# A change to a kernel

A Trainium2 kernel in raw Bass. Each change is traced through the code before it is run; then its result is given, and at the end why.

## The inputs

From the reference program:

~~~python
D_MODEL = 1024
BATCH = 1
SEQ = 256
DEPTH = 2
EPS = 1e-6
GLA_HEADS = 4
GLA_DK = 128
GLA_DV = 256
GLA_GATE_RANK = 16
GLA_GATE_TAU = 16.0
GLA_CHUNK = 64
GLA_PROJ = GLA_HEADS * (2 * GLA_DK + 2 * GLA_DV) + GLA_GATE_RANK
SWA_HEADS = 16
SWA_KV_HEADS = 4
SWA_GROUP = SWA_HEADS // SWA_KV_HEADS
SWA_HEAD_DIM = 64
SWA_WINDOW = 128
SWA_BLOCK = 128
ROT_DIM = SWA_HEAD_DIM // 4
ROPE_THETA = 500000.0
PEER_HEADS = 8
PEER_N_KEYS = 128
PEER_EXPERTS = PEER_N_KEYS * PEER_N_KEYS
PEER_TOPK = 16
PEER_QDIM = 256
PEER_BLOCK = 128
DEPTH_2 = 1
RET_HEADS = 4
RET_DK = 256
RET_DV = 256
RET_CHUNK = 128
MLA_HEADS = 8
MLA_NOPE = 128
MLA_ROPE = 64
MLA_V = 128
MLA_Q_LORA = 384
MLA_KV_LORA = 256
ATTN_BLOCK = 128
ROPE_THETA_2 = 10000.0
N_GROUPS = 4
EXPERTS_PER_GROUP = 8
TOP_K = 2
D_EXPERT = 256
RET_QK_W = RET_HEADS * RET_DK
RET_V_W = RET_HEADS * RET_DV
MLA_V_W = MLA_HEADS * MLA_V
IN_W = sum(SPLITS)
_drawn_inputs = setup_inputs
def setup_inputs(seed=0):
    out = dict(first_inputs(seed))
    for name, value in second_inputs(seed + 1).items():
        if name != "x":
            out[name + "_2"] = value
    return out
def setup_inputs(seed=0):
    import zlib
    import numpy as np
    out = dict(_drawn_inputs(seed))
    spreads = {}
    factors = {'norm_g': 3.077,
     'gla_b_g2': 3.75,
     'gla_norm_g': 5.56,
     'kv_mod_b': 4.792,
     'kv_norm_g': 8.0,
     'swa_sinks': 6.986,
     'norm1_2': 7.397,
     'norm2_2': 4.484,
     'q_norm_2': 8.0,
     'kv_norm_2': 8.0,
     'b_grp_2': 8.0,
     'b_exp_2': 6.089,
     'final_norm_2': 2.844}
    for name, (base, spread) in spreads.items():
        noise = np.random.default_rng([zlib.crc32(name.encode()), seed]).standard_normal(out[name].shape)
        drawn = base * np.exp(spread * noise) if base else spread * noise
        out[name] = __import__('jax').numpy.asarray(drawn.astype(out[name].dtype))
    for name, factor in factors.items():
        out[name] = (out[name] * factor).astype(out[name].dtype)
    return out
~~~

## The kernel

This version passes the check below. Parts that the changes do not touch are left out, as marked.

~~~python
from contextlib import ExitStack
import numpy as np
import concourse.bass as bass
from concourse import mybir
F32 = mybir.dt.float32
F32R = mybir.dt.float32r
I32 = mybir.dt.int32
U32 = mybir.dt.uint32
ALU = mybir.AluOpType
ACT = mybir.ActivationFunctionType
AX = mybir.AxisListType
P = 128
D = 1024
T = 256
DC = D // P
TT = T // P
# ... lines 17 to 20 left out
SH, SKV, SHD = 16, 4, 64
PH, NK, TOPK = 8, 128, 16
# ... lines 23 to 26 left out
NE = NG * EG
HG = 4
NEG = -1.0e30
# ... lines 30 to 40 stand in the diff
V_FIRST = 16
N_V = NK
V_ROWS = 3 * NK // 2
# ... lines 44 to 49 left out
MODS_DOWN = ((56, 88), (104, 136))
MODS_UP = (((40, 56), (88, 104)), ((136, 152),))
UP_ROWS = 16
UP_FROM = tuple(NK - 2 * UP_ROWS * len(segs) for segs in MODS_UP)
UP_DONE = tuple(UP_ROWS * sum(len(segs) for segs in MODS_UP[:l]) for l in range(3))
MODS_MOE = (152, 160)
BLOCKS = TT * 2
STEPS = NE + BLOCKS - 1
# ... lines 58 to 60 left out
SPLIT = [(name, k) for name, first, last in
# ... lines 62 to 75 left out
N_SLOTS = sum(n for _, n in STREAM)
# ... lines 77 to 85 left out
def offsets(table):
    at, out = 0, {}
# ... lines 88 to 109 left out
def shape_constants():
# ... lines 111 to 115 left out
    c["iota"] = np.tile(r, (P, 1))
# ... lines 117 to 154 left out
        for jb, lo in ((0, 0), (1, P)):
# ... lines 156 to 158 left out
    c["slots"] = np.tile(np.arange(BLOCKS * P), (P, 1))
# ... lines 160 to 163 left out
def block_program(nc, stream, vecs, xin, pos, wg2, subk, consts, consts_g, consts_s, consts2, consts_e, out):
    ctx = ExitStack()
    with ctx:
        def sb(name, shape, dt=F32):
            return ctx.enter_context(nc.sbuf_tensor(name, shape, dt))
        ring_all = sb("ring", [P, RING, CH])
        ring = [ring_all[:, i, :] for i in range(RING)]
        xT = sb("xT", [P, DC, T])
        hT = sb("hT", [P, DC, T])
        modv = sb("modv", [P, 160])
# ... lines 174 to 180 left out
        rs = sb("rs", [P, T])
        mean = sb("mean", [P, 4, T])
        route = mean[:, 0:3, :]
# ... lines 184 to 192 stand in the diff
        ARENA = NK * T
        N_LOADS = 5
        ROUTE_TILE = 56
        arena_at = nc.sbuf_base
        arena = sb("arena", [P, ARENA])
        def rounded(name, at, n):
            return nc.alloc_sbuf_tensor_at(name, [P, n], F32R, offset=arena_at + 4 * at)[:, :]
        bank = [ctx.enter_context(nc.psum_tensor(f"bank{i}", [P, 512], F32)) for i in range(8)]
        root = bank[6][:, T:2 * T]
        def V(name):
            return vec[:, VO[name][0]:VO[name][1]]
        def C(name):
            return cst[:, CO[name][0]:CO[name][1]]
        ident, ones, iota = C("ident"), C("ones"), C("iota")
        one_col = C("cols")[:, 4:5]
# ... lines 208 to 219 left out
        def sem(name):
            if name not in sems:
                sems[name] = ctx.enter_context(nc.semaphore(name))
            return sems[name]
        counts = {}
        def signal(name):
            counts[name] = counts.get(name, 0) + 1
            return sem(name)
        def signalled(name):
            return counts[name]
# ... lines 230 to 239 left out
        def head_rows(h, heads):
            per = heads // DC
# ... lines 242 to 245 left out
        ring_free = sem("ring_free")
        up_landed = [sem(f"up_landed{i}") for i in range(2)]
# ... lines 248 to 305 left out
        W = arena[:, 0:NK * T].rearrange("p (i t) -> p i t", i=NK)
# ... lines 307 to 365 left out
        E.upto, E.before = rope_c[:, 0:NE], rope_c[:, NE:2 * NE]
# ... lines 367 to 371 left out
        E.row = rope_s[:, 180:180 + STEPS]
        E.steps = rs[:, 0:5 * 36].bitcast(I32).rearrange("p (r s) -> p r s", r=5)
        UP_ROW, DOWN_ROW, BLOCK_NO, SLOT_AT, GATE_AT = range(5)
        E.slots = mean[:, 1:4, :].rearrange("p a t -> p (a t)")[:, CEO["slots"][0]:CEO["slots"][1]]
# ... lines 376 to 378 left out
        E.first = rounded("e_first", 18 * CH, CH).rearrange("p (a s) -> p a s", a=2)
        E.sort = rounded("e_sort", 19 * CH, CH).rearrange("p (a s) -> p a s", a=2)
        E.back = a_parts[:, :, :, :].rearrange("p x a t -> p (x a) t")
# ... lines 382 to 409 left out
        def v_used(sp, n, c, it=0):
# ... lines 411 to 426 left out
        def mod_parts(seg):
            if seg == MODS_GLA:
                return [arena[:, 2 * CH + i * P:2 * CH + (i + 1) * P] for i in range(24)]
            if seg == MODS_MOE:
                return [arena[:, ARENA - 3 * CH + i * P:ARENA - 3 * CH + (i + 1) * P] for i in range(8)]
            return [hT[:, 4 + i, 0:P] for i in range(4)]
        def first_buffer(i):
            return arena[:, 5 * CH + (i % 2) * CH:5 * CH + (i % 2 + 1) * CH]
        def first_part(i):
            return arena[:, 7 * CH + i * P:7 * CH + (i + 1) * P]
# ... lines 437 to 443 stand in the diff
            def slots(it, lo, hi):
                for k in range(lo, hi):
                    s = (at + k) % RING
                    sp.wait_ge(ring_free, it * RING + (at + k + 1))
                    sp.dma_start(ring[s][:, :], stream[it * RING + (main_row(at) + k)]).then_inc(landed[s], 16)
# ... lines 449 to 468 stand in the diff
                if RING <= i < RING + FIRST_MODS:
                    m = i - RING
                    if m in DIRECT_MODS:
                        sp.wait_ge(sem("first_direct"), DIRECT_MODS.index(m) + 1)
                    else:
                        sp.wait_ge(sem("first_product"), SUMMED_MODS.index(m) + 1)
# ... lines 475 to 477 left out
            def loads(first, last):
                whole = (last - first) // RING
                row = main_row(first)
                with sp.Fori(0, whole) as r:
                    for s in range(RING):
                        slot_ = (first + s) % RING
# ... lines 484 to 487 left out
            def mod_load(seg, m):
                j = mod_number(m)
                if m >= seg[0] + 2:
                    sp.wait_ge(sem("mod_made"), j - 1)
                sp.dma_start(mod_buffers(seg)[j % 2], stream[mod_row(m)]).then_inc(mod_landed[j % 2], 16)
            def loads_with_mods(first, last, seg, m, at):
                for i in range(first, last):
                    load(i)
                    for _ in range(at.count(i)):
                        mod_load(seg, m)
                        m += 1
                return m
# ... lines 500 to 514 stand in the diff
                for c in range(V_FIRST, V_FIRST + DRING):
                    if c % DRING < DRING - RING:
                        sp.wait_ge(sem(f"{n}_gated"), RING * (c % DRING + 1))
                    else:
                        v_used(sp, n, c - DRING)
                    v_load(c)
# ... lines 521 to 537 left out
            at = [8, 10, 14, gla + 1] + [gla + 2 + 3 * i // 2 for i in range(14)] + [gla + 27] * 6
# ... lines 539 to 570 left out
            row = step_row(UP_ROW, 1)
            for u in (2, 3):
                up_load(u, bass.ds(row, 4))
            row = step_row(UP_ROW, 2)
# ... lines 575 to 579 left out
            for p in range(3, STEPS):
                row = step_row(UP_ROW, p)
# ... lines 582 to 584 left out
                row = step_row(DOWN_ROW, p - 1)
# ... lines 586 to 589 left out
            row = step_row(DOWN_ROW, STEPS - 1)
# ... lines 591 to 817 left out
        def peer_pe(pe, l):
# ... lines 819 to 822 left out
            for a in range(TT):
                for h in range(PH):
# ... lines 825 to 829 left out
                    for half in range(2):
                        mm = pe.matmul(t[:, half * NK:(half + 1) * NK], R.q[:, 2 * h + half, a * P:(a + 1) * P],
                                       R.subk[:, half, :], start=True, stop=True)
# ... lines 833 to 835 left out
            up_pe(pe, l, 0, ROUTE_TILE)
            pe.wait_ge(sem(f"{n}_picked"), TT)
            for a in range(TT):
# ... lines 839 to 881 stand in the diff
                        w = w_parts[half % HALVES]
                        for q in range(4):
                            ws = slice(q * P, (q + 1) * P)
                            for i, (wp, hp) in enumerate(((0, 0), (0, 1), (1, 0))):
                                mm = pe.matmul(bank[k][:, 0:T], w[:, wp, ws], h_parts[:, hp, 4 * j + q, :],
                                               start=(j == 0 and q == 0 and i == 0),
                                               stop=(j == 1 and q == 3 and i == 2))
                                if j == 0 and q == 0 and i == 0:
                                    mm.then_inc(ring_free, 1)
                        mm.then_inc(sem(f"{n}_half_free"), 1)
                    if rows is not None and k % 2:
                        i = k // 2
                        pe.wait_ge(sem("up_made"), it * 2 + (UP_DONE[l] + UP_ROWS * rows + i + 1))
                        column(pe, bank[7][:, bass.ds(it * 2 + (UP_ROWS * rows + i), 1)], up_part(i)).then_inc(sem("up_column"), 1)
# ... lines 896 to 901 stand in the diff
                          start=False, stop=False, skip_group_check=True)
            with pe.Fori(0, NK // 16) as it:
                for k in range(16):
                    for e in range(2):
                        half = 2 * k + e
                        pe.wait_ge(sem(f"{n}_low"), it * 32 + (2 * NK + half + 1))
# ... lines 908 to 940 left out
        def attention_pe(pe, n, heads, vcols, vtok):
            def turned(h):
# ... lines 943 to 1345 left out
        def peer_act(act, l):
            n = f"p{l}"
            evict_split(act, evictions(act, f"peer{l}_q", f"{n}_q", lambda j: R.q[:, j, :], 16))
            base = MO[f"peer{l}_u"][0]
            def high(i_k, count, landing, table):
                slot_ = (table + i_k) % RING
                act.wait_ge(landed[slot_], landing)
                for j in range(2):
                    half = 2 * i_k + j
# ... lines 1355 to 1363 stand in the diff
                for h in range(PH):
                    copy_act(act, R.s[:, a, 2 * h:2 * h + 2, :], f"{n}_s{a}{h}",
                             lambda t: t[:, 0:2 * NK].rearrange("p (g n) -> p g n", g=2))
# ... lines 1367 to 1400 stand in the diff
                for j in range(2):
                    half = 2 * k + j
                    act.wait_ge(sem(f"{n}_parts_free"), it * 32 + (half + 1))
# ... lines 1404 to 1410 stand in the diff
                               ACT.Copy).then_inc(sem(f"{n}_ahigh"), 1)
            for k in range(16):
                down_high(k)
            with act.Fori(0, NK // 16 - 1) as it:
# ... lines 1415 to 1435 left out
        def attention_copies_act(act, n, heads, split):
            def out(h):
                act.wait_ge(full_sem(f"{n}_o{h}"), filled(f"{n}_o{h}"))
                rows, c = head_rows(h, heads)
# ... lines 1440 to 1463 left out
        def mix_act(act):
# ... lines 1465 to 1486 left out
            at = work.index(next(of for of in work if of[0] == ("gate_r", 0)))
# ... lines 1488 to 1533 left out
            def high(u):
                act.wait_ge(sem(f"v_landed{u % RAWS}"), V_LANDED[0] + 16 * (u // RAWS + 1))
                if u >= PARTED:
                    act.wait_ge(sem("e_half"), u - PARTED + 1)
                for s in (slice(0, 2), slice(2, 4)):
                    act.activation(E.hl[u % PARTED][:, 0, s, :], E.raw[:, u % RAWS, s, :], ACT.Copy).then_inc(sem("e_high"), 1)
# ... lines 1540 to 1635 left out
            dve.tensor_tensor(t, r, r, ALU.mult).then_inc(signal("dve_step"), 1)
            dve.wait_ge(sem("dve_step"), signalled("dve_step"))
            dve.scalar_tensor_tensor(t, t, -0.5, m, ALU.mult, ALU.mult).then_inc(signal("dve_step"), 1)
            dve.wait_ge(sem("dve_step"), signalled("dve_step"))
            dve.scalar_tensor_tensor(r if out is None else out, t, 1.5, r, ALU.add, ALU.mult).then_inc(signal("dve_step"), 1)
            dve.wait_ge(sem("dve_step"), signalled("dve_step"))
# ... lines 1642 to 1654 left out
            dve.tensor_scalar(w, mean[:, 0, :], EPS, None, ALU.mult).then_inc(signal("dve_step"), 1)
            dve.wait_ge(sem("dve_step"), signalled("dve_step"))
# ... lines 1657 to 1664 left out
            dve.wait_ge(sem("dve_step"), signalled("dve_step"))
# ... lines 1666 to 1670 left out
                dve.tensor_copy(h_parts[:, 0, cs, :], src[:, cs, :]).then_inc(signal("dve_step"), 1)
                dve.wait_ge(sem("dve_step"), signalled("dve_step"))
# ... lines 1673 to 1677 left out
            dve.tensor_copy(h_parts[:, 0, 0:4, :], A.o[:, 0:4, :]).then_inc(signal("dve_step"), 1)
            dve.wait_ge(sem("dve_step"), signalled("dve_step"))
# ... lines 1680 to 1705 left out
                dve.tensor_scalar(tmp, r, lim, step, op, ALU.mult).then_inc(signal("dve_step"), 1)
                dve.wait_ge(sem("dve_step"), signalled("dve_step"))
                dve.tensor_tensor(r, r, tmp, ALU.add).then_inc(signal("dve_step"), 1)
                dve.wait_ge(sem("dve_step"), signalled("dve_step"))
            dve.tensor_scalar(r, r, PI_IN, -PI_IN, ALU.min, ALU.max).then_inc(signal("dve_step"), 1)
            dve.wait_ge(sem("dve_step"), signalled("dve_step"))
# ... lines 1712 to 1726 left out
                    dve.tensor_tensor(buf[:, 0:w], buf[:, 0:w], buf[:, w:2 * w], ALU.add).then_inc(signal("dve_step"), 1)
                    dve.wait_ge(sem("dve_step"), signalled("dve_step"))
# ... lines 1729 to 1732 left out
            dve.tensor_tensor(modv[:, 0:FIRST_MODS], t[:, 0:FIRST_MODS], V("mod_b")[:, 0:FIRST_MODS], ALU.add).then_inc(free_sem("mod"), 1)
# ... lines 1734 to 1738 left out
            dve.tensor_tensor(modv[:, at], tile_of(f"mods{g}")[:, 0:8], V("mod_b")[:, at], ALU.add).then_inc(free_sem(f"mods{g}"), 1)
# ... lines 1740 to 1744 left out
            dve.tensor_copy(ang, posi).then_inc(signal("dve_step"), 1)
            dve.wait_ge(sem("dve_step"), signalled("dve_step"))
            dve.tensor_scalar(ang, ang, inv, None, ALU.mult).then_inc(signal("dve_step"), 1)
            dve.wait_ge(sem("dve_step"), signalled("dve_step"))
            dve.tensor_scalar(k.bitcast(I32), ang, 1.0 / TWO_PI, None, ALU.mult).then_inc(signal("dve_step"), 1)
            dve.wait_ge(sem("dve_step"), signalled("dve_step"))
            dve.tensor_copy(kf, k.bitcast(I32)).then_inc(signal("dve_step"), 1)
            dve.wait_ge(sem("dve_step"), signalled("dve_step"))
            for c in (C1, C2, C3):
                dve.scalar_tensor_tensor(ang, kf, -c, ang, ALU.mult, ALU.add).then_inc(signal("dve_step"), 1)
                dve.wait_ge(sem("dve_step"), signalled("dve_step"))
            wrap(dve, ang, kf)
            dve.tensor_scalar(rope_s[:, :], ang, 1.0, None, ALU.mult).then_inc(signal("dve_step"), 1)
            dve.wait_ge(sem("dve_step"), signalled("dve_step"))
            dve.tensor_scalar(rope_c[:, :], ang, TWO_PI / 4, None, ALU.add).then_inc(signal("dve_step"), 1)
            dve.wait_ge(sem("dve_step"), signalled("dve_step"))
# ... lines 1761 to 1763 left out
            dve.tensor_scalar(rope_s[:, :], rope_s[:, :], sign, None, ALU.mult).then_inc(signal("dve_step"), 1)
            dve.wait_ge(sem("dve_step"), signalled("dve_step"))
        def gains_dve(dve, which):
            for i, g, at in which:
                dve.scalar_tensor_tensor(gain[:, i, :], modv[:, at:at + 8], 1.0, V(g), ALU.add, ALU.mult).then_inc(signal("dve_step"), 1)
            dve.wait_ge(sem("dve_step"), signalled("dve_step"))
        def exp_dve(dve, dst, x, tmp, tmp2):
            k = tmp.bitcast(I32)
            dve.tensor_scalar(k, x, 1.0 / LN2, None, ALU.mult).then_inc(signal("dve_step"), 1)
            dve.wait_ge(sem("dve_step"), signalled("dve_step"))
            dve.tensor_copy(tmp2, k).then_inc(signal("dve_step"), 1)
            dve.wait_ge(sem("dve_step"), signalled("dve_step"))
            dve.scalar_tensor_tensor(x, tmp2, -LN2_HI, x, ALU.mult, ALU.add).then_inc(signal("dve_step"), 1)
            dve.wait_ge(sem("dve_step"), signalled("dve_step"))
            dve.scalar_tensor_tensor(x, tmp2, -LN2_LO, x, ALU.mult, ALU.add).then_inc(signal("dve_step"), 1)
            dve.wait_ge(sem("dve_step"), signalled("dve_step"))
            dve.tensor_scalar(k, tmp2, 127.0, None, ALU.add).then_inc(signal("dve_step"), 1)
            dve.wait_ge(sem("dve_step"), signalled("dve_step"))
# ... lines 1782 to 1793 left out
        def gla_dve(dve):
# ... lines 1795 to 1838 left out
            for n in range(NCH - 1):
                for h in range(GH):
# ... lines 1841 to 1845 left out
                    else:
                        ins = dve.scalar_tensor_tensor(new, G.st[:, h, n % 2, :], G.dec[:, h, n:n + 1], t[:, 0:GDV],
# ... lines 1848 to 1852 left out
            for h in range(GH):
                dve.wait_ge(sem("g_sq"), h + 1)
                ins = dve.tensor_tensor(G.o[:, 2 * h:2 * h + 2, :], bank[4 + h][:, :].rearrange("p (e t) -> p e t", e=2),
# ... lines 1856 to 1874 left out
                    dve.tensor_tensor(G.o[:, 2 * h:2 * h + 2, :], G.o[:, 2 * h:2 * h + 2, :],
                                      r[:, h % 2:h % 2 + 1, :].broadcast_to([P, 2, T]), ALU.mult).then_inc(signal("g_y"), 1)
            for g in (3, 4):
# ... lines 1878 to 1910 stand in the diff
            values_p = bank[7][:, TOPK:TOPK + 256].rearrange("p (g k) -> p g k", g=16)
            parts_dve(dve, n, f"{l}b")
            for j in range(2, 16):
                split_lows(dve, f"peer{l}_q", j)
            dve.tensor_copy(iota16, iota[:, 0:TOPK]).then_inc(signal("dve_step"), 1)
            dve.wait_ge(sem("dve_step"), signalled("dve_step"))
            for a in range(TT):
# ... lines 1918 to 2008 left out
                dve.tensor_tensor(w3, w3,
                                            R.sum[:, 8:16].unsqueeze(2).broadcast_to([P, PH, TOPK]), ALU.mult).then_inc(signal(f"{n}_picked"), 1)
                dve.wait_ge(sem(f"{n}_picked"), signalled(f"{n}_picked"))
            for a in range(TT):
                dve.wait_ge(sem("turned"), TT * l + a + 1)
# ... lines 2014 to 2057 stand in the diff
                    dve.wait_ge(sem(f"{n}_high"), it * 32 + (2 * NK + half + 1))
                    w = d_parts[half % DHALVES]
                    dve.tensor_tensor(w[:, 1, :], v_slot(l, k)[:, j * 512:(j + 1) * 512],
                                      w[:, 0, :].bitcast(F32), ALU.subtract).then_inc(sem(f"{n}_low"), 1)
                dve.wait_ge(sem(f"{n}_ahigh"), it * 16 + (k + 1))
                dve.tensor_tensor(a_parts[:, k % 2, 1, :], W[:, bass.ds(it * 16 + k, 1), :].rearrange("p i t -> p (i t)"),
                                  a_parts[:, k % 2, 0, :].bitcast(F32), ALU.subtract).then_inc(sem(f"{n}_gated"), 1)
# ... lines 2065 to 2072 left out
            lo, hi = MODS_DOWN[l]
# ... lines 2074 to 2261 left out
        def moe_dve(dve):
# ... lines 2263 to 2301 left out
            def step(ins):
                ins.then_inc(signal("dve_step"), 1)
                dve.wait_ge(sem("dve_step"), signalled("dve_step"))
# ... lines 2305 to 2372 left out
            def low(u):
                for i, s in enumerate((slice(0, 2), slice(2, 4))):
                    dve.wait_ge(sem("e_high"), 2 * u + i + 1)
                    ins = dve.tensor_tensor(E.hl[u % PARTED][:, 1, s, :], E.raw[:, u % RAWS, s, :],
                                            E.hl[u % PARTED][:, 0, s, :].bitcast(F32), ALU.subtract)
                ins.then_inc(sem("e_low"), 1)
            def hidden(p):
                at = dve.value_load(E.steps[0:1, GATE_AT, p:p + 1], min_val=0, max_val=BLOCKS * NE - 1)
# ... lines 2381 to 2406 left out
            def y_low(c):
                cs = slice(c * P, (c + 1) * P)
                dve.wait_ge(sem("e_yhigh"), c + 1)
                dve.tensor_tensor(E.yp[1][:, :, cs], E.y[:, :, cs], E.yp[0][:, :, cs].bitcast(F32), ALU.subtract).then_inc(sem("e_ylow"), 1)
# ... lines 2411 to 2413 left out
            for c in range(DC):
                if c + 3 < DC:
                    y_low(c + 3)
# ... lines 2417 to 2442 stand in the diff
            c2_b = cact[:, 8:16].unsqueeze(2).broadcast_to([P, DC, P])
            for lo, hi, c in ((0, 2, c_b), (2, 8, c2_b if l else c_b)):
                with pool.Fori(0, hi - lo) as it:
                    for i in range(4):
                        j = j0 + 4 * lo + i
                        mod_pool(pool, seg, i, j, c, it)
        def moe_pool(pool):
            for a in range(TT):
                for h in range(2):
                    tile, ds = f"e_xt{a}{h}", slice(h * 512, (h + 1) * 512)
# ... lines 2453 to 2455 left out
            for u in range(2):
                for i, s in enumerate((slice(0, 2), slice(2, 4))):
                    pool.wait_ge(sem("e_high"), 2 * u + i + 1)
                    ins = pool.tensor_tensor(E.hl[u][:, 1, s, :], E.raw[:, u, s, :], E.hl[u][:, 0, s, :].bitcast(F32), ALU.subtract)
# ... lines 2460 to 2465 left out
            for p in range(1, STEPS):
                at = pool.value_load(E.steps[0:1, SLOT_AT, p:p + 1], min_val=0, max_val=(BLOCKS - 1) * P)
# ... lines 2468 to 2475 left out
        def mod_pool(pool, seg, i, j, c_b, it=None):
            buf, part = mod_buffers(seg)[j % 2], mod_parts(seg)[i % len(mod_parts(seg))]
            b3 = buf.rearrange("p (k n) -> p k n", k=DC)
            step = lambda k: 3 * j + k if it is None else it * 12 + (3 * j + k)
# ... lines 2480 to 2623 left out
~~~

## The check

Each version is built for the chip and then run in the instruction-level simulator with its race detector on. The run must end, and the outputs must be finite and agree with the reference within bounds. A version can fail by a data race, a semaphore race, a deadlock, NaN or inf, wrong values, a read of memory that it has not written, or a refusal by the build. The simulator fills memory that was never written with NaN and refuses most reads of bytes that still belong to an earlier tile. The race detector takes semaphore waits and drains, with what follows from them, as order. Queue order serves between TensorE's matmuls and transposes, except in the row-tile case below; on another engine it does not order a compute instruction's write after an earlier compute instruction's read, whatever the distance. It also counts as data races, when nothing orders them, two engines on one PSUM bank and 32-partition quadrant, reads included; two matmuls from different row tiles of one tiling mode into one bank and quadrant; and two Pool instructions in which different Q7 cores both read or both write the same 16 partitions, the cores being counted from each operand's start partition. A wait on an engine's compute instruction covers its earlier compute instructions. Most reads of SBUF or PSUM bytes last written under another tensor's name are refused, padding included.

## Change 1, to the kernel above

~~~diff
--- before.py
+++ after.py
@@ -30,11 +30,9 @@
 LOW = -3.0e38
 RING = 4
 HALVES = 4
-TURN = 16
-GROUPS = TURN // 4
-SCALED_G = (0, 2)
-PICKED_G = (1, 3)
-RELU_G = 3
+GROUP = 4
+GROUPS = T // GROUP
+TABLE_TILE = NK - GROUPS
 CH = 1024
 DHALVES = 8
 DRING = 8
@@ -184,9 +182,9 @@
         h_parts = sb("h_parts", [P, 2, DC, T], F32R)
         w_all = sb("w_parts", [P, HALVES, 2, CH // 2], F32R)
         w_parts = [w_all[:, i, :, :] for i in range(HALVES)]
-        hot1 = hT[:, :, :].rearrange("p s (k n) -> p (s k) n", k=2)
-        hot2 = h_parts[:, 0, :, :].rearrange("p s (k n) -> p (s k) n", k=2)
         a_parts = sb("a_parts", [P, 2, 2, T], F32R)
+        hot1 = hT[:, 4:8, :].rearrange("p s (k n) -> p (s k) n", k=2)
+        hot2 = a_parts[:, :, :, :].rearrange("p x a t -> p (x a t)").rearrange("p (s n) -> p s n", n=P)
         spare = h_parts[:, :, :, :].rearrange("p a c t -> p (a c t)")
         d_parts = [w_parts[i][:, :, :] for i in range(HALVES)]
         d_parts += [spare[:, i * CH:(i + 1) * CH].rearrange("p (a n) -> p a n", a=2) for i in range(DHALVES - HALVES)]
@@ -437,7 +435,7 @@
         def mod_number(m):
             return m - FIRST_MODS - sum(hi - lo for segs in MODS_UP for lo, hi in segs if m >= hi)
         def up_buffer(i):
-            return hT[:, 4 * i:4 * i + 4, :].rearrange("p c t -> p (c t)")
+            return hT[:, 2 * i:2 * i + 2, :].rearrange("p c t -> p (c t)")
         def up_part(i):
             return rs[:, i * P:(i + 1) * P]
         def up_loads(sp, l):
@@ -449,20 +447,21 @@
             for n, (lo, hi) in enumerate(MODS_UP[l]):
                 at = MO[f"peer{l}_u"][0] + UP_FROM[l] + 2 * UP_ROWS * n
                 row, done = mod_row(lo), UP_DONE[l] + UP_ROWS * n
-                for i in range(2):
-                    if n == 0:
-                        sp.wait_ge(ring_free, at - RING)
-                    if done:
-                        sp.wait_ge(sem("up_made"), done - 1 + i)
-                    sp.dma_start(up_buffer(i), stream[row + 3 * i]).then_inc(up_landed[i], 16)
                 if n == 0:
                     slots(-1, 0, RING)
+                for k in range(4):
+                    r, i = k // 2, k % 2
+                    slots(0, k, k + 1)
+                    if done + r:
+                        sp.wait_ge(sem("up_made" if i else "up_half"), done + r)
+                    sp.dma_start(up_buffer(i), stream[row + 3 * r, :, i * 512:(i + 1) * 512]).then_inc(up_landed[i], 16)
                 with sp.Fori(0, UP_ROWS // 2 - 1) as it:
-                    for i in range(2):
-                        slots(it, 2 * i, 2 * i + 2)
-                        sp.wait_ge(sem("up_made"), it * 2 + (done + i + 1))
-                        sp.dma_start(up_buffer(i), stream[it * 6 + (row + 3 * (i + 2))]).then_inc(up_landed[i], 16)
-                slots(UP_ROWS // 2 - 1, 0, RING)
+                    for k in range(4):
+                        r, i = k // 2, k % 2
+                        slots(it, RING + k, RING + k + 1)
+                        sp.wait_ge(sem("up_made" if i else "up_half"), it * 2 + (done + 2 + r))
+                        sp.dma_start(up_buffer(i), stream[it * 6 + (row + 3 * (2 + r)), :, i * 512:(i + 1) * 512])\
+                          .then_inc(up_landed[i], 16)
         @block.sync
         def _(sp):
             def load(i, row=None):
@@ -500,15 +499,15 @@
             def v_loads(l):
                 n, base, seg = f"p{l}", SO[f"peer{l}_v"][0], MODS_DOWN[l]
                 j0, row0 = mod_number(seg[0]), mod_row(seg[0])
-                def v_load(c):
+                def v_load(c, row=True):
                     sp.dma_start(v_slot(l, c), stream[base + 3 * (c // 2) + c % 2]).then_inc(v_landed(c), 16)
-                    if c % 4 == 3:
+                    if row and c % 4 == 3:
                         mod_load(seg, seg[0] + c // 4)
                 for c in range(RING):
                     sp.wait_ge(sem(f"{n}_low"), 2 * (NK - RING + c + 1))
-                    if c == RING - 1:
-                        sp.wait_ge(sem(f"{n}_table_free"), GROUPS + T // 4)
-                    v_load(c)
+                    v_load(c, False)
+                sp.wait_ge(sem(f"{n}_applied"), GROUPS + 2)
+                mod_load(seg, seg[0])
                 for c in range(RING, V_FIRST):
                     v_used(sp, n, c - RING)
                     v_load(c)
@@ -839,43 +838,37 @@
                 for k in range(3):
                     mm = pe.transpose(bank[4 + a][:, k * P:(k + 1) * P], R.pick[:, a, k, :], ident)
                 mm.then_inc(sem("turned"), 1)
-            if UP_FROM[l] > ROUTE_TILE:
-                up_pe(pe, l, ROUTE_TILE, UP_FROM[l])
+            up_pe(pe, l, ROUTE_TILE, TABLE_TILE)
             if l == 0:
                 pe.sem_inc(sem("up_column"), 2)
-            for i in range(len(MODS_UP[l])):
-                first = UP_FROM[l] + 2 * UP_ROWS * i
-                up_pe(pe, l, first, first + 2 * UP_ROWS, rows=i)
-            pe.sem_inc(sem(f"{n}_hot_free"), GROUPS)
-            pe.sem_inc(sem(f"{n}_table_free"), GROUPS)
-            pe.sem_inc(sem(f"{n}_parts_free"), HALVES)
-            with pe.Fori(0, T // TURN) as it:
-                for k in range(GROUPS):
-                    pe.wait_ge(sem(f"{n}_table_free"), it * GROUPS + (k + 1))
-                    if k == RELU_G:
-                        pe.wait_ge(sem(f"{n}_relu_hot2"), it + 1)
-                    else:
-                        pe.wait_ge(sem(f"{n}_hot2"), it * (GROUPS - 1) + (k + 1))
-                    if k in PICKED_G:
-                        pe.wait_ge(sem(f"{n}_picked_hot"), it * len(PICKED_G) + (PICKED_G.index(k) + 1))
-                    else:
-                        pe.wait_ge(sem(f"{n}_scaled_hot"), it * len(SCALED_G) + (SCALED_G.index(k) + 1))
-                    for s in range(4 * k, 4 * k + 4):
-                        mm = pe.matmul(bank[4 + k][:, (s % 4) * P:(s % 4 + 1) * P], hot2[:, s, :].bitcast(F32),
-                                       hot1[:, s, :], start=True, stop=True)
-                    mm.then_inc(sem(f"{n}_hot_free"), 1)
-            pe.wait_ge(sem(f"{n}_table_free"), GROUPS + T // 4)
-            pe.wait_ge(sem(f"{n}_hot_free"), GROUPS + T // 4)
-            pe.sem_inc(sem(f"{n}_parts_free"), DHALVES - HALVES)
-            pe.wait_ge(sem(f"{n}_gelu"), NK)
+            pe.sem_inc(sem(f"{n}_tabled"), 2)
+            for half in range(2):
+                first = TABLE_TILE + NK // 4 * half
+                up_pe(pe, l, first, first + NK // 4, rows=(first - UP_FROM[l]) // (2 * UP_ROWS) if first >= UP_FROM[l] else None,
+                      tables=GROUPS // 2 * half)
+            pe.sem_inc(sem(f"{n}_parts_free"), DHALVES)
+            pe.wait_ge(sem(f"{n}_applied"), GROUPS + 2)
             down_pe(pe, l)
             pe.wait_ge(sem("mods"), l + 1)
             act_y, dve_y = sem(f"{n}_ysb"), sem(f"{n}_ysb_dve")
             back_pe(pe, n, "kv" if l == 0 else "mid", {0: ((act_y, 1), (dve_y, 1)), 2: ((act_y, 2), (dve_y, 2))})
-        def up_pe(pe, l, first, last, rows=None):
+        def table_pe(pe, n, it, k, first):
+            pe.wait_ge(sem(f"{n}_hots"), it * 4 + (first + k + 1))
+            if k % 2:
+                pe.wait_ge(sem(f"{n}_hot2"), it * 2 + (first // 2 + k // 2 + 1))
+            pe.wait_ge(sem(f"{n}_applied"), it * 4 + (first + k + 1))
+            for s in range(GROUP):
+                slot_ = GROUP * (k % 2) + s
+                mm = pe.matmul(bank[4 + k % 2][:, s * P:(s + 1) * P], hot2[:, slot_, :].bitcast(F32), hot1[:, slot_, :],
+                               start=True, stop=True)
+            mm.then_inc(sem(f"{n}_tabled"), 1)
+        def up_pe(pe, l, first, last, rows=None, tables=None):
             n = f"p{l}"
             with pe.Fori(0, (last - first) // 4) as it:
                 for k in range(4):
+                    if tables is not None:
+                        table_pe(pe, n, it, k, tables)
+                        pe.wait_ge(sem(f"{n}_gated_tile"), it * 4 + (tables + k + 1))
                     for j in range(2):
                         half = 2 * k + j
                         pe.wait_ge(sem(f"{n}_low"), it * 8 + (2 * first + half + 1))
@@ -896,6 +889,8 @@
         def down_pe(pe, l):
             n = f"p{l}"
             for b in range(4, 8):
+                if b == 7:
+                    pe.wait_ge(sem("up_rows"), l + 1)
                 pe.matmul(bank[b][:, 0:384], C("cols")[0:1, 5:6].broadcast_to([1, P]), cst[0:1, 0:384],
                           start=True, stop=False, skip_group_check=True)
                 pe.matmul(bank[b][:, 384:512], C("cols")[0:1, 5:6].broadcast_to([1, P]), cst[0:1, 0:P],
@@ -1355,9 +1350,9 @@
                     act.wait_ge(sem(f"{n}_half_free"), count + (j + 1))
                     act.activation(w_parts[half % HALVES][:, 0, :], ring[slot_][:, j * 512:(j + 1) * 512],
                                    ACT.Copy).then_inc(sem(f"{n}_high"), 1)
-            def gelu(i, k, count):
+            def gelu(i, k, count, out=None):
                 act.wait_ge(sem(f"{n}_half_free"), HALVES + count)
-                act.activation(W[:, i, :], bank[k][:, 0:T], ACT.Gelu).then_inc(sem(f"{n}_gelu"), 1)
+                act.activation(W[:, i, :] if out is None else out, bank[k][:, 0:T], ACT.Gelu).then_inc(sem(f"{n}_gelu"), 1)
             def tile_at(i):
                 return 16 * ((base + i) // RING + 1)
             for a in range(TT):
@@ -1367,34 +1362,26 @@
                     if a == TT - 1 and h in (2, 5):
                         high(h // 3, 2 * (h // 3), tile_at(h // 3), base)
             high(2, 4, tile_at(2), base)
-            for first, last in ((0, ROUTE_TILE), (ROUTE_TILE, NK - 8)):
-                if first:
-                    act.wait_ge(sem(f"{n}_picked"), TT)
-                with act.Fori(first // 8, last // 8) as it:
-                    for k in range(8):
-                        gelu(bass.ds(it * 8 + k, 1), k % 4, it * 16 + 2 * (k + 1))
-                        high((k + 3) % 8, it * 16 + 2 * (k + 3), it * 32 + tile_at(k + 3), base)
+            with act.Fori(0, ROUTE_TILE // 8) as it:
+                for k in range(8):
+                    gelu(bass.ds(it * 8 + k, 1), k % 4, it * 16 + 2 * (k + 1))
+                    high((k + 3) % 8, it * 16 + 2 * (k + 3), it * 32 + tile_at(k + 3), base)
+            act.wait_ge(sem(f"{n}_picked"), TT)
+            for i in range(ROUTE_TILE, TABLE_TILE):
+                gelu(slice(i, i + 1), i % 4, 2 * (i + 1))
+                high((i + 3) % 8, 2 * (i + 3), tile_at(i + 3), base)
+                if i == ROUTE_TILE:
+                    act.wait_ge(sem("turned"), TT * (l + 1))
+                at = TABLE_TILE + 4 * (i - ROUTE_TILE)
+                act.activation(W[:, at:at + 4, :], W[:, 0:4, :], ACT.Copy, scale=0.0, bias=1.0).then_inc(sem(f"{n}_ones"), 1)
+            with act.Fori(TABLE_TILE // 8, NK // 8 - 1) as it:
+                for k in range(8):
+                    gelu(None, k % 4, it * 16 + 2 * (k + 1), bank[k % 4][:, 0:T])
+                    high((k + 3) % 8, it * 16 + 2 * (k + 3), it * 32 + tile_at(k + 3), base)
             for i in range(NK - 8, NK):
-                gelu(slice(i, i + 1), i % 4, 2 * (i + 1))
+                gelu(None, i % 4, 2 * (i + 1), bank[i % 4][:, 0:T])
                 if i + 3 < NK:
                     high((i + 3) % 8, 2 * (i + 3), tile_at(i + 3), base)
-            act.wait_ge(sem("negated"), l + 1)
-            for it in range(T // TURN):
-                for i, k in enumerate(SCALED_G):
-                    act.wait_ge(sem(f"{n}_diff"), it * GROUPS + (k + 1))
-                    part = hot1[:, 4 * k:4 * k + 4, :]
-                    act.activation(part, part, ACT.Abs).then_inc(sem(f"{n}_abs"), 1)
-                    act.wait_ge(sem(f"{n}_abs"), it * len(SCALED_G) + (i + 1))
-                    for s in range(4 * k, 4 * k + 4):
-                        tok = slice(it * TURN + s, it * TURN + s + 1)
-                        ins = act.activation(hot1[:, s, :], hot1[:, s, :], ACT.Relu, scale=mean[:, 3, tok],
-                                             bias=route[:, 2, tok])
-                    ins.then_inc(sem(f"{n}_scaled_hot"), 1)
-                act.wait_ge(sem(f"{n}_diff2"), it + 1)
-                part = hot2[:, 4 * RELU_G:4 * RELU_G + 4, :]
-                act.activation(part, part.bitcast(F32), ACT.Abs).then_inc(sem(f"{n}_abs2"), 1)
-                act.wait_ge(sem(f"{n}_abs2"), it + 1)
-                act.activation(part, part.bitcast(F32), ACT.Relu, scale=-1.0, bias=one_col).then_inc(sem(f"{n}_relu_hot2"), 1)
             def down_high(k, it=0):
                 c = k
                 act.wait_ge(v_landed(c), it * 32 + v_landed_at(l, c))
@@ -1404,7 +1391,9 @@
                     act.activation(d_parts[half % DHALVES][:, 0, :], v_slot(l, c)[:, j * 512:(j + 1) * 512],
                                    ACT.Copy).then_inc(sem(f"{n}_high"), 1)
                 if k == 0:
-                    act.wait_ge(sem(f"{n}_table_free"), GROUPS + T // 4)
+                    act.wait_ge(sem(f"{n}_applied"), GROUPS + 2)
+                if k == 1:
+                    act.wait_ge(sem(f"{n}_gated_tile"), GROUPS + 4)
                 if k >= 2:
                     act.wait_ge(sem(f"{n}_parts_free"), it * 32 + (DHALVES + 2 * (k - 1)))
                 act.activation(a_parts[:, k % 2, 0, :], W[:, bass.ds(it * 16 + k, 1), :].rearrange("p i t -> p (i t)"),
@@ -1878,33 +1867,32 @@
                 mods_dve(dve, g)
             gains_dve(dve, ((1, "ng0b", 32),))
             update_dve(dve, "g_out", mod(16))
-        def up_mods_dve(dve, l):
-            sums = [bank[6][:, i * P:(i + 1) * P] for i in range(2)]
+        def up_row_dve(dve, l, row, done, j, it=0):
             c = cact[:, 8 * l:8 * l + 8]
-            steps = 2 * (DC - 1)
-            for n in range(len(MODS_UP[l])):
-                done = UP_DONE[l] + UP_ROWS * n
-                with dve.Fori(0, UP_ROWS // 2) as it:
-                    for k in range(DC):
-                        for i in range(2):
-                            w = up_buffer(i)[:, k * P:(k + 1) * P]
-                            if k == 0:
-                                dve.wait_ge(up_landed[i], it * 16 + (done * 8 + 16))
-                                dve.tensor_scalar(sums[i], w, c[:, 0:1], None, ALU.mult).then_inc(sem("up_step"), 1)
-                                continue
-                            dve.wait_ge(sem("up_step"), it * steps + (done // 2 * steps + 2 * k - 1 + i))
-                            if k < DC - 1:
-                                dve.scalar_tensor_tensor(sums[i], w, c[:, k:k + 1], sums[i], ALU.mult, ALU.add)\
-                                   .then_inc(sem("up_step"), 1)
-                            else:
-                                dve.wait_ge(sem("up_column"), it * 2 + (done + i + 1))
-                                dve.scalar_tensor_tensor(up_part(i), w, c[:, k:k + 1], sums[i], ALU.mult, ALU.add)\
-                                   .then_inc(sem("up_made"), 1)
+            r = row % 2
+            total = bank[6][:, r * P:(r + 1) * P]
+            at = lambda n, per: it * (2 * per) + ((done + row) * per + n)
+            w = up_buffer(j // 4)[:, j % 4 * P:(j % 4 + 1) * P]
+            if j % 4 == 0:
+                dve.wait_ge(up_landed[j // 4], at(16, 16))
+            if j == 0:
+                dve.tensor_scalar(total, w, c[:, 0:1], None, ALU.mult).then_inc(sem("up_step"), 1)
+                return
+            if j == 4:
+                dve.wait_ge(sem("up_half"), at(1, 1))
+            else:
+                dve.wait_ge(sem("up_step"), at(j if j < 4 else j - 1, 6))
+            if j == 7:
+                dve.wait_ge(sem("up_column"), at(1, 1))
+            out = up_part(r) if j == 7 else total
+            dve.scalar_tensor_tensor(out, w, c[:, j:j + 1], total, ALU.mult, ALU.add)\
+               .then_inc(sem({3: "up_half", 7: "up_made"}.get(j, "up_step")), 1)
+        def up_rows_dve(dve, l):
             dve.wait_ge(sem("up_column"), UP_DONE[l + 1] + 2)
             for n, (lo, hi) in enumerate(MODS_UP[l]):
-                dve.tensor_tensor(modv[:, lo:hi], bank[7][:, UP_ROWS * n:UP_ROWS * (n + 1)], V("mod_b")[:, lo:hi], ALU.add)\
-                   .then_inc(signal("dve_step"), 1)
-            dve.wait_ge(sem("dve_step"), signalled("dve_step"))
+                ins = dve.tensor_tensor(modv[:, lo:hi], bank[7][:, UP_ROWS * n:UP_ROWS * (n + 1)], V("mod_b")[:, lo:hi], ALU.add)
+            ins.then_inc(sem("up_rows"), 1)
+            dve.wait_ge(sem("up_rows"), l + 1)
         def peer_dve(dve, l):
             n = f"p{l}"
             iota16 = bank[7][:, 0:TOPK]
@@ -2014,44 +2002,57 @@
                 dve.tensor_copy(route[:, :, a * P:(a + 1) * P],
                                 bank[4 + a][:, 0:384].rearrange("p (k t) -> p k t", k=3)).then_inc(sem(f"{n}_route"), 1)
             dve.wait_ge(sem(f"{n}_route"), TT)
-            dve.tensor_scalar(mean[:, 3, :], route[:, 2, :], -1.0, None, ALU.mult).then_inc(sem("negated"), 1)
-            up_mods_dve(dve, l)
-            dve.wait_ge(sem(f"{n}_gelu"), NK)
-            def apply_tables(it, k):
-                dve.wait_ge(sem(f"{n}_hot_free"), it * GROUPS + (GROUPS + k + 1))
-                part = W[:, :, bass.ds(it * TURN + 4 * k, 4)]
-                dve.tensor_tensor(part, part, bank[4 + k][:, :].rearrange("p (t i) -> p i t", t=4),
-                                  ALU.mult).then_inc(sem(f"{n}_table_free"), 1)
-            iota_p, gates_p = bank[0][:, 0:P], bank[0][:, P:P + T]
-            dve.tensor_copy(iota_p, iota)
-            dve.tensor_copy(gates_p, route[:, 2, :]).then_inc(signal("dve_step"), 1)
-            dve.wait_ge(sem("dve_step"), signalled("dve_step"))
-            def ones2(it, k):
-                dve.wait_ge(sem(f"{n}_hot_free"), it * GROUPS + (k + 1))
-                dve.tensor_tensor(hot2[:, 4 * k:4 * k + 4, :], iota_p.unsqueeze(1).broadcast_to([P, 4, P]),
-                                  route[:, 1, bass.ds(it * TURN + 4 * k, 4)].unsqueeze(2).broadcast_to([P, 4, P]),
-                                  ALU.is_equal).then_inc(sem(f"{n}_hot2"), 1)
-            def picked(it, k):
-                dve.wait_ge(sem(f"{n}_diff"), it * GROUPS + (k + 1))
-                part = hot1[:, 4 * k:4 * k + 4, :]
-                dve.scalar_tensor_tensor(part, part, 0.0, gates_p[:, bass.ds(it * TURN + 4 * k, 4)].unsqueeze(2)
-                                         .broadcast_to([P, 4, P]), ALU.is_equal, ALU.mult).then_inc(sem(f"{n}_picked_hot"), 1)
-            for k in range(GROUPS):
-                if k != RELU_G:
-                    ones2(0, k)
-            picked(0, 1)
-            with dve.Fori(0, T // TURN - 1) as it:
-                for k in range(GROUPS):
-                    apply_tables(it, k)
-                    if k != RELU_G:
-                        ones2(it + 1, k)
-                    if k == 0:
-                        picked(it, 3)
-                picked(it + 1, 1)
-            for k in range(GROUPS):
-                apply_tables(T // TURN - 1, k)
-                if k == 0:
-                    picked(T // TURN - 1, 3)
+            iota_p = bank[6][:, T:T + P]
+            dve.tensor_copy(iota_p, iota).then_inc(signal("dve_step"), 1)
+            dve.memset(W[:, TABLE_TILE + NK // 4:NK, :], 1.0).then_inc(signal("dve_step"), 1)
+            dve.wait_ge(sem("dve_step"), signalled("dve_step"))
+            dve.sem_inc(sem(f"{n}_applied"), 2)
+            dve.sem_inc(sem(f"{n}_gated_tile"), 4)
+            def row_step(first, it, k, j):
+                if first >= UP_FROM[l] - TABLE_TILE:
+                    i = (first + TABLE_TILE - UP_FROM[l]) // (2 * UP_ROWS)
+                    up_row_dve(dve, l, k // 2, UP_DONE[l] + UP_ROWS * i, 4 * (k % 2) + j, it)
+            def make_hots(first, it, k):
+                dve.wait_ge(sem(f"{n}_tabled"), it * 4 + (first + k + 1))
+                at = it * 16 + GROUP * (first + k)
+                for s in range(GROUP):
+                    ins = dve.tensor_scalar(hot1[:, GROUP * (k % 2) + s, :], iota_p, route[:, 0, bass.ds(at + s, 1)],
+                                            route[:, 2, bass.ds(at + s, 1)], ALU.is_equal, ALU.mult)
+                    row_step(first, it, k, s)
+                if k % 2 == 0:
+                    ins = dve.tensor_tensor(hot2[:, 0:GROUP, :], iota_p.unsqueeze(1).broadcast_to([P, GROUP, P]),
+                                            route[:, 1, bass.ds(at, GROUP)].unsqueeze(2).broadcast_to([P, GROUP, P]), ALU.is_equal)
+                    ins.then_inc(sem(f"{n}_hots"), 1)
+                else:
+                    dve.sem_inc(sem(f"{n}_hots"), 1)
+            def apply_table(first, it, k):
+                dve.wait_ge(sem(f"{n}_tabled"), it * 4 + (first + k + 3))
+                part = W[:, :, bass.ds(it * 16 + GROUP * (first + k), GROUP)]
+                dve.tensor_tensor(part, part, bank[4 + k % 2][:, :].rearrange("p (t i) -> p i t", t=GROUP), ALU.mult)\
+                   .then_inc(sem(f"{n}_applied"), 1)
+            def gate_tile(first, it, k):
+                dve.wait_ge(sem(f"{n}_gelu"), it * 4 + (TABLE_TILE + first + k + 1))
+                part = W[:, bass.ds(it * 4 + (TABLE_TILE + first + k), 1), :].rearrange("p i t -> p (i t)")
+                dve.tensor_tensor(part, part, bank[k % 4][:, 0:T], ALU.mult).then_inc(sem(f"{n}_gated_tile"), 1)
+            for k in range(4):
+                make_hots(0, 0, k)
+                if k == 1:
+                    dve.wait_ge(sem(f"{n}_ones"), TABLE_TILE - ROUTE_TILE)
+                if k >= 1:
+                    apply_table(0, 0, k - 1)
+                if k >= 2:
+                    gate_tile(0, 0, k - 2)
+            for first, turns in ((4, GROUPS // 8 - 1), (GROUPS // 2, GROUPS // 8)):
+                back = 1 if first == 4 else 0
+                with dve.Fori(back, turns + back) as it:
+                    for k in range(4):
+                        make_hots(first - 4 * back, it, k)
+                        apply_table(first - 4 * back, it, k - 1)
+                        gate_tile(first - 4 * back, it, k - 2)
+            apply_table(GROUPS, 0, -1)
+            gate_tile(GROUPS, 0, -2)
+            gate_tile(GROUPS, 0, -1)
+            up_rows_dve(dve, l)
             def down_low(k, it=0):
                 for j in range(2):
                     half = 2 * k + j
@@ -2417,26 +2418,26 @@
                 update_dve(dve, "e_y", mod(112 + 40), (c,))
         def peer_pool(pool, l):
             n, base = f"p{l}", MO[f"peer{l}_u"][0]
-            with pool.Fori(0, NK // 4) as it:
+            def lows(it, k):
+                for j in range(2):
+                    half = 2 * k + j
+                    pool.wait_ge(sem(f"{n}_high"), it * 8 + (half + 1))
+                    w = w_parts[half % HALVES]
+                    pool.tensor_tensor(w[:, 1, :], ring[(base + k) % RING][:, j * 512:(j + 1) * 512],
+                                       w[:, 0, :].bitcast(F32), ALU.subtract).then_inc(sem(f"{n}_low"), 1)
+            with pool.Fori(0, TABLE_TILE // 4) as it:
                 for k in range(4):
-                    for j in range(2):
-                        half = 2 * k + j
-                        pool.wait_ge(sem(f"{n}_high"), it * 8 + (half + 1))
-                        w = w_parts[half % HALVES]
-                        pool.tensor_tensor(w[:, 1, :], ring[(base + k) % RING][:, j * 512:(j + 1) * 512],
-                                           w[:, 0, :].bitcast(F32), ALU.subtract).then_inc(sem(f"{n}_low"), 1)
+                    lows(it, k)
             pool.wait_ge(sem(f"{n}_route"), TT)
-            with pool.Fori(0, T // TURN) as it:
-                for k in range(GROUPS):
-                    pool.wait_ge(sem(f"{n}_hot_free"), it * GROUPS + (k + 1))
-                    pool.tensor_tensor(hot1[:, 4 * k:4 * k + 4, :], iota.unsqueeze(1).broadcast_to([P, 4, P]),
-                                       route[:, 0, bass.ds(it * TURN + 4 * k, 4)].unsqueeze(2).broadcast_to([P, 4, P]),
-                                       ALU.subtract).then_inc(sem(f"{n}_diff"), 1)
-                pool.wait_ge(sem(f"{n}_gelu"), NK)
-                pool.tensor_tensor(hot2[:, 4 * RELU_G:4 * RELU_G + 4, :], iota.unsqueeze(1).broadcast_to([P, 4, P]),
-                                   route[:, 1, bass.ds(it * TURN + 4 * RELU_G, 4)].unsqueeze(2).broadcast_to([P, 4, P]),
-                                   ALU.subtract).then_inc(sem(f"{n}_diff2"), 1)
-            pool.wait_ge(sem(f"{n}_hot_free"), GROUPS + T // 4)
+            with pool.Fori(TABLE_TILE // 4, NK // 4) as it:
+                for k in range(4):
+                    if k % 2:
+                        pool.wait_ge(sem(f"{n}_tabled"), it * 4 + (k + 1 - TABLE_TILE))
+                        pool.tensor_tensor(hot2[:, GROUP:2 * GROUP, :], iota.unsqueeze(1).broadcast_to([P, GROUP, P]),
+                                           route[:, 1, bass.ds(it * 16 + GROUP * (k - TABLE_TILE), GROUP)].unsqueeze(2)
+                                           .broadcast_to([P, GROUP, P]), ALU.is_equal).then_inc(sem(f"{n}_hot2"), 1)
+                    lows(it, k)
+            pool.wait_ge(sem(f"{n}_applied"), GROUPS + 2)
             seg = MODS_DOWN[l]
             first, j0 = (0, 2)[l], mod_number(seg[0])
             c_b = cact[:, 0:8].unsqueeze(2).broadcast_to([P, DC, P])
~~~

### Trace

**Step 1. Hunks in order.**
- Constants: `GROUP = 4`, `GROUPS = 64`, `TABLE_TILE = 64`. TURN, SCALED_G, PICKED_G and RELU_G go.
- Views: hot1 becomes `hT[:, 4:8]` (8 slots of 128). hot2 becomes a view of a_parts (8 slots), so h_parts stays live for the up matmuls.
- up_buffer: 512 columns in `hT[:, 2i:2i+2]`. up_loads brings each row in halves and uses `up_half` and `up_made`.
- v_loads: the first mod load waits on `applied`.
- PE: new table_pe, and up_pe takes `tables`. `tabled`, `hots`, `applied` and `gated_tile` replace `hot_free` and `table_free`.
- ACT: tiles 64 to 127 are gelu'd in place in banks 0 to 3. W tiles 64 to 95 are set to one. The Abs/Relu path goes.
- DVE: up_row_dve, make_hots, apply_table and gate_tile, with iota in bank 6.
- Pool: lows, with odd hot2 groups from tile 64 on.

**Step 2. Do the trip counts agree?** UP_FROM is (64, 96). The two up_pe calls cover tiles 64..95 and 96..127, 8 trips each, with tables 0 and 32. For l=0 rows is 0, then 1. For l=1 it is None, then 0. DVE does groups 0..3 unrolled, then first=4 with `Fori(1, 8)` and first 0, giving 4..31, then first=32 with `Fori(0, 8)`, giving 32..63. The tail adds apply 63 and gates 62 and 63. Pool with it=16, k=1 gives column 256+4·(1-64)=4, which is group 1. The counts match.

**Step 3. Can the new semaphores deadlock?** Let g be the group. PE table g needs hots g+1 and applied g+1, which is apply(g-2) on top of the initial 2. make_hots(g) needs tabled g+1, which is table g-2 on top of the initial 2. Tile 64+g needs gated_tile g+1, so gate(g-4). Iteration g on DVE issues make_hots(g), apply(g-1), gate(g-2).
- At g=0 and 1 the seeds suffice for make_hots; apply(0) also needs table 0, which waits for hots 1 and a seeded `applied`.
- At g=2, make_hots needs table 0, apply(1) needs table 1, and gate(0) needs gelu 65, so tile 64. All were issued on PE before table 2.
- At g=63 the pattern is the same.
- ACT's high(i+3) needs tile i+1 finished, whose table needs make_hots behind gate(g-2), and that gelu is already done.

No cycle appears.

**Step 4. Are banks 0 to 3 safe with in-place gelu?** ACT waits for half_free 4+2(i+1), then rewrites the bank. DVE's gate waits on `gelu`. PE's next use, four tiles later, waits on gated_tile. Banks 4 and 5 are covered by `applied` and `tabled`. These waits are enough.

**Step 5. Who writes W tiles 64..127 before apply(0)?** ACT runs i=56..63 with `at` 64..92, four tiles each, through `ones`. DVE memsets 96..127 and waits on dve_step. apply(0) follows `dve.wait_ge(sem(f"{n}_ones"), 8)`. The old arena contents are released by the picked and turned waits. Every tile is initialised.

**Step 6. Are the views reused safely downstream?** a_parts is first rewritten by down_high(0) after applied 66, so after table 63. The mod parts in hT[4:8] and the first mod load wait for the same value. The last row step reads hT[0:4] in make_hots(63), ahead of apply(63). PE's `sem_inc(parts_free, 8)` is no completion signal, but ACT has already waited for half_free 4+256 in gelu(127), so the up matmuls are over. That early increment is harmless.

**Step 7. Does `hots` cover hot1 for odd groups?** Even groups attach the increment to the tensor_tensor, which follows all four tensor_scalars. Odd groups run `dve.sem_inc(sem(f"{n}_hots"), 1)`. The Trainium skill's PSUM page states that an increment on a sequencer instruction waits only for dispatch of the earlier engine instructions. For l=1, g=1 there is no row step. DVE issues tensor_scalar into hot1 slots 4..7, then the bare increment. PE table 1 waits hots 2, hot2 1 (a Pool instruction) and applied 2 (seeded), then reads hot1 slots 4..7. None of these waits follows from completion of the slot 7 write. If sem_inc is such a sequencer instruction, this is an unordered write and read. How the builder lowers it is not printed, so the step stays likely.

**Step 8. Do apply and gate overlap in W on one engine?** apply(g) reads and writes `W[:, :, 4g:4g+4]`, every tile. gate(g) reads and writes W tile 64+g, every token. They cross. Take iteration g=2: `apply_table(0, 0, 1)` writes W[64, tokens 4..7] and increments `applied`. Next on DVE is `gate_tile(0, 0, 0)`, which reads W[64, 0..255]. Its only wait is gelu 65. gelu 65 follows from tile 64, which needed gated_tile 1 (seeded) and table 0, not apply(1). DVE never waits on `applied`. The Trainium skill's VectorE page says the DRAIN does not make a same-engine read after write safe without a semaphore. The access pair is adjacent and unordered.

**Step 9. Is the reverse direction ordered?** gate(g-2) is followed, in iteration g+1, by apply(g), which writes the tokens 4g.. of tile 64+g-2 that gate(g-2) read. apply(g) waits for table g. Table g follows hots(g), which precedes apply(g-1) and gate(g-2) and so reaches back only to gate(g-3). With row steps in make_hots(g+1), s=1 waits on the up_step of s=0, which covers gate(g-2). For l=1, groups 0..31, `first >= 32` is false, so no row step exists. At g=2 there, gate(0) reads W[64], and apply(2) later writes tokens 8..11 of it, with make_hots(3) waiting only on tabled 4 (table 1). Queue order does not order a write after an earlier read on this engine. The middle trip g=16 is the same. This pair is a data race by the check's stated rule.

**Step 10. Remaining places.** up_half and up_made counts: row done+row has j=3 giving up_half done+row+1, and j=4 waits for that. up_step increases by 6 per row (j=0,1,2,4,5,6), and j=5 waits for 4 of them, matching `j - 1`. The next row's j=0 rewrites the other 128-column sum. up_column is seeded by 2 and read as done+row+1, so it matches. Each gate, apply and row instruction has one PSUM tensor input, which is legal. The landing counts are 16 per half-row on each up_landed, matching `at(16, 16)`.

**Step 11. Weighing.** Waits, counts, banks and initialisation hold, so a deadlock or an unwritten read is unlikely. The crossing of apply_table and gate_tile in W has no DVE self-wait (Steps 8 and 9), and the bare increment for odd hots (Step 7) adds a second unordered pair. Both are unordered accesses to SBUF and need no unlucky schedule for a detector. The forecast is a data race, met in the table phase. The remaining chance of a pass rests on queue order or sem_inc counting for more than stated.

Verdict before the run: it fails with a data race (chance of passing: 12 in 100).

### Result

The version was refused by the build.

~~~text
AssertionError: tensor_tensor on nc.gpsimd: is_equal with in0 dt.float32, in1 dt.float32 and out dt.float32r has no Pool-engine datapath: with a floating-point out the Pool engine runs only pow, or add, subtract and mult on floating-point inputs (neuron-cc: NCC_IBIR766 "the Pool engine only supports pow/add/subtract/mult for float TensorTensor", or NCC_IXCG966 / NCC_IXCG083 when in0 is a 32- or 64-bit integer); use nc.vector.tensor_tensor
  line 2621, in kernel: block_program(nc, *args, out)
  line 2498, in block_program: @block.gpsimd
  line 2503, in _: peer_pool(pool, 0)
  line 2436, in peer_pool: pool.tensor_tensor(hot2[:, GROUP:2 * GROUP, :], iota.unsqueeze(1).broadcast_to([P, GROUP, P]),
~~~

## Trying a fix

The build stops at `peer_pool`'s `pool.tensor_tensor(hot2[:, GROUP:2 * GROUP, :]`: `is_equal` on two float32 inputs with a float32r output, which Pool does not run. The change gave odd hot2 groups to Pool; the old code used `ALU.subtract` there. `lows` subtracts, so no other printed Pool line slips. DVE already compares the even groups, so it can take all of them without an Abs and Relu chain. The PE wait on `hot2` then goes, and `hots` sits on a real instruction for odd groups, which also closes Step 7. Steps 8 and 9 stand behind the refusal. `apply_table` must wait for gate g-2, count 4 + (g-2) + 1 = g+3 of `gated_tile`, and afterwards for its own `applied` count, 2 + g + 1 = g+3.

~~~diff
--- before.py
+++ after.py
@@ -855,6 +855,4 @@
         def table_pe(pe, n, it, k, first):
             pe.wait_ge(sem(f"{n}_hots"), it * 4 + (first + k + 1))
-            if k % 2:
-                pe.wait_ge(sem(f"{n}_hot2"), it * 2 + (first // 2 + k // 2 + 1))
             pe.wait_ge(sem(f"{n}_applied"), it * 4 + (first + k + 1))
             for s in range(GROUP):
@@ -2020,15 +2018,15 @@
                                             route[:, 2, bass.ds(at + s, 1)], ALU.is_equal, ALU.mult)
                     row_step(first, it, k, s)
-                if k % 2 == 0:
-                    ins = dve.tensor_tensor(hot2[:, 0:GROUP, :], iota_p.unsqueeze(1).broadcast_to([P, GROUP, P]),
-                                            route[:, 1, bass.ds(at, GROUP)].unsqueeze(2).broadcast_to([P, GROUP, P]), ALU.is_equal)
-                    ins.then_inc(sem(f"{n}_hots"), 1)
-                else:
-                    dve.sem_inc(sem(f"{n}_hots"), 1)
+                lo = GROUP * (k % 2)
+                ins = dve.tensor_tensor(hot2[:, lo:lo + GROUP, :], iota_p.unsqueeze(1).broadcast_to([P, GROUP, P]),
+                                        route[:, 1, bass.ds(at, GROUP)].unsqueeze(2).broadcast_to([P, GROUP, P]), ALU.is_equal)
+                ins.then_inc(sem(f"{n}_hots"), 1)
             def apply_table(first, it, k):
                 dve.wait_ge(sem(f"{n}_tabled"), it * 4 + (first + k + 3))
+                dve.wait_ge(sem(f"{n}_gated_tile"), it * 4 + (first + k + 3))
                 part = W[:, :, bass.ds(it * 16 + GROUP * (first + k), GROUP)]
                 dve.tensor_tensor(part, part, bank[4 + k % 2][:, :].rearrange("p (t i) -> p i t", t=GROUP), ALU.mult)\
                    .then_inc(sem(f"{n}_applied"), 1)
+                dve.wait_ge(sem(f"{n}_applied"), it * 4 + (first + k + 3))
             def gate_tile(first, it, k):
                 dve.wait_ge(sem(f"{n}_gelu"), it * 4 + (TABLE_TILE + first + k + 1))
@@ -2432,9 +2430,4 @@
             with pool.Fori(TABLE_TILE // 4, NK // 4) as it:
                 for k in range(4):
-                    if k % 2:
-                        pool.wait_ge(sem(f"{n}_tabled"), it * 4 + (k + 1 - TABLE_TILE))
-                        pool.tensor_tensor(hot2[:, GROUP:2 * GROUP, :], iota.unsqueeze(1).broadcast_to([P, GROUP, P]),
-                                           route[:, 1, bass.ds(it * 16 + GROUP * (k - TABLE_TILE), GROUP)].unsqueeze(2)
-                                           .broadcast_to([P, GROUP, P]), ALU.is_equal).then_inc(sem(f"{n}_hot2"), 1)
                     lows(it, k)
             pool.wait_ge(sem(f"{n}_applied"), GROUPS + 2)
~~~

No Pool comparison is left, and every `hots` increment now follows its group's hot1 and hot2 writes. The added waits name increments that DVE has already issued: apply 63 needs 66 of `gated_tile`, which gate 61 supplies, and then 66 of `applied`, its own. They should add no deadlock. The build never reached the simulator, so a hidden fault in the left-out slot loads or in the reuse of hT and a_parts remains the main risk. A pass is somewhat likelier than not. Chance of passing: 64 in 100.

The patched version passed the check.

The run confirms that the refusal is gone and that the added waits deadlock nothing; no chip ran it. The patch cures the fault for the check. It gives up Pool's share of the `hot2` work, which now falls to DVE. The waits in `apply_table` were not tested alone, so the pass does not prove Steps 8 and 9. Pool's wait on `route` no longer guards a read in its second loop and could go.

## Why change 1 failed

What Pool may compute depends on the operation together with the dtypes; the builder's message is the source of that rule. It is applied while `peer_pool(pool, 0)` is traced, before any wait or schedule is tried. Before the change Pool only formed differences of iota and route for the hot buffers. ACT or DVE made one-hots of those, and DVE made the other `hot2` groups by comparison.

On a chip. The build refuses this version, so no program exists and nothing reaches a chip.

The trace in hindsight. No step visited the operation of the new Pool instruction. Step 2 checked only its column index, Step 7 named it as "a Pool instruction", and Step 10 tested operand legality only as "one PSUM tensor input". The removed lines hinted at the limit: Pool had used `ALU.subtract` for both hot buffers.

Step 11 and the verdict named the wrong failure: the race they forecast concerned code that never ran, so Steps 7 to 9 were not put to the test. Step 10 is also inexact where it gives each row instruction one PSUM tensor input: the `tensor_scalar` at `j == 0` has only `w`, a view of `hT` in SBUF, as its tensor input, which is legal too. The patched version orders those pairs. Its `hots` increment follows a `tensor_tensor` in every group, and `apply_table` waits on `gated_tile` before its write and on `applied` after it. That agrees with the trace's reading, but it does not prove that the checker would have reported those pairs.

To carry over. When a change gives Pool a `tensor_tensor`, check its ALU operation against the input and output dtypes before tracing any semaphore: with a floating-point output the build lets Pool run only pow, or add, subtract and mult on floating-point inputs, so a comparison such as `is_equal` into float32r is refused.
